# Expert weight refills in the routed feed-forward loop: reuse codes in the job table, semaphore credits in place of dummy transfers, and a new refill order

A Trainium2 kernel in raw Bass, reviewed for correctness before it was run.

## The reference

~~~python
import jax, jax.numpy as jnp
from jax import lax
import numpy as np
D_MODEL = 1024
BATCH = 1
SEQ = 512
DEPTH = 1
HGRN_HEADS = 8
HGRN_DK = 128
HGRN_DV = 128
HGRN_WIDTH = HGRN_HEADS * HGRN_DK
HGRN_CHUNK = 64
CONV_CH = D_MODEL // 2
CONV_WIDTH = 31
N_EXPERTS = 16
N_GROUPS = 4
EXPERTS_PER_GROUP = N_EXPERTS // N_GROUPS
TOP_K = 2
EXPERT_FF = 512
IN_COLS = 4 * HGRN_WIDTH + 2 * CONV_CH + 2 * D_MODEL
EPS = 1e-6
kernel_name = "hgrn2_conformer_gated_moe_adaln"
def _rmsnorm(x, g):
    xf = x.astype(jnp.float32)
    y = xf * lax.rsqrt(jnp.mean(xf * xf, axis=-1, keepdims=True) + EPS)
    return (y * g.astype(jnp.float32)).astype(x.dtype)
def _layernorm(x, g, b):
    xf = x.astype(jnp.float32)
    mu = jnp.mean(xf, axis=-1, keepdims=True)
    var = jnp.mean(jnp.square(xf - mu), axis=-1, keepdims=True)
    y = (xf - mu) * lax.rsqrt(var + EPS)
    return (y * g.astype(jnp.float32) + b.astype(jnp.float32)).astype(x.dtype)
def _modulate(h, shift, scale):
    return h * (1.0 + scale[:, None, :]) + shift[:, None, :]
def _hgrn2_chunkwise(q, k, v, log_f):
    B, S, H, DK = q.shape
    DV = v.shape[-1]
    N, C = S // HGRN_CHUNK, HGRN_CHUNK
    def to_chunks(t):
        return t.astype(jnp.float32).reshape(B, N, C, H, t.shape[-1]).transpose(1, 0, 3, 2, 4)
    qc, kc, vc = to_chunks(q), to_chunks(k), to_chunks(v)
    bc = jnp.cumsum(to_chunks(log_f), axis=-2)
    causal = jnp.tril(jnp.ones((C, C), dtype=bool))[:, :, None]
    def step(state, inp):
        q_, k_, v_, b_ = inp
        diff = b_[:, :, :, None, :] - b_[:, :, None, :, :]
        decay = jnp.where(causal, jnp.exp(jnp.where(causal, diff, 0.0)), 0.0)
        scores = jnp.einsum('bhtk,bhsk,bhtsk->bhts', q_, k_, decay)
        o_intra = jnp.einsum('bhts,bhsv->bhtv', scores, v_)
        o_inter = jnp.einsum('bhtk,bhkv->bhtv', q_ * jnp.exp(b_), state)
        b_last = b_[:, :, -1, :]
        k_dec = k_ * jnp.exp(b_last[:, :, None, :] - b_)
        new_state = jnp.exp(b_last)[..., None] * state + jnp.einsum('bhsk,bhsv->bhkv', k_dec, v_)
        return new_state, o_intra + o_inter
    state0 = jnp.zeros((B, H, DK, DV), jnp.float32)
    _, out = lax.scan(step, state0, (qc, kc, vc, bc))
    return out.transpose(1, 0, 3, 2, 4).reshape(B, S, H, DV).astype(v.dtype)
def _token_mixer(h, w_in, lb, onorm_g, w_o_hgrn, conv_w, conv_b, ln_g, ln_b, w_o_conv, w_out):
    B, S, _ = h.shape
    proj = h @ w_in
    cuts = [HGRN_WIDTH, 2 * HGRN_WIDTH, 3 * HGRN_WIDTH, 4 * HGRN_WIDTH,
            4 * HGRN_WIDTH + CONV_CH, 4 * HGRN_WIDTH + 2 * CONV_CH,
            4 * HGRN_WIDTH + 2 * CONV_CH + D_MODEL]
    q, fz, i, og, ca, cb, gate_a, gate_b = jnp.split(proj, cuts, axis=-1)
    f = lb + (1.0 - lb) * jax.nn.sigmoid(fz.astype(jnp.float32))
    log_f = jnp.log(f)
    k = (1.0 - f).astype(h.dtype)
    hs = (B, S, HGRN_HEADS, HGRN_DK)
    o = _hgrn2_chunkwise((q * (HGRN_DK ** -0.5)).reshape(hs), k.reshape(hs),
                         jax.nn.silu(i).reshape(B, S, HGRN_HEADS, HGRN_DV), log_f.reshape(hs))
    o = _rmsnorm(o, onorm_g).reshape(B, S, HGRN_HEADS * HGRN_DV) * jax.nn.silu(og)
    y_a = o @ w_o_hgrn
    u = ca * jax.nn.sigmoid(cb)
    kern = conv_w.astype(u.dtype).reshape(CONV_WIDTH, 1, CONV_CH)
    u = lax.conv_general_dilated(u, kern, window_strides=(1,), padding=[(CONV_WIDTH - 1, 0)],
                                 dimension_numbers=('NWC', 'WIO', 'NWC'),
                                 feature_group_count=CONV_CH) + conv_b
    u = jax.nn.silu(_layernorm(u, ln_g, ln_b))
    y_b = u @ w_o_conv
    merged = jax.nn.sigmoid(gate_a) * y_a + jax.nn.sigmoid(gate_b) * y_b
    return merged @ w_out
def _moe(h, w_router, router_bias, w_gate, w_up, w_down):
    B, S, D = h.shape
    T = B * S
    hf = h.reshape(T, D)
    scores = jax.nn.sigmoid((hf @ w_router).astype(jnp.float32))
    sel = scores + router_bias.astype(jnp.float32)
    grp = sel.reshape(T, N_GROUPS, EXPERTS_PER_GROUP)
    group_score = lax.top_k(grp, 2)[0].sum(-1)
    g_idx = jnp.argmax(group_score, axis=-1)
    in_grp = jnp.take_along_axis(grp, g_idx[:, None, None], axis=1)[:, 0]
    _, loc = lax.top_k(in_grp, TOP_K)
    e_idx = g_idx[:, None] * EXPERTS_PER_GROUP + loc
    w = jnp.take_along_axis(scores, e_idx, axis=1)
    w = w / jnp.sum(w, axis=-1, keepdims=True)
    comb = jnp.einsum('tk,tke->te', w, jax.nn.one_hot(e_idx, N_EXPERTS, dtype=jnp.float32)).astype(h.dtype)
    y = jnp.zeros_like(hf)
    for e in range(N_EXPERTS):
        a = jax.nn.silu(hf @ w_gate[e]) * (hf @ w_up[e])
        y = y + comb[:, e:e + 1] * (a @ w_down[e])
    return y.reshape(B, S, D)
def setup_inputs(seed: int = 0) -> dict:
    key = jax.random.key(seed)
    ks = jax.random.split(key, 24)
    f32 = jnp.float32
    def nrm(k, shape, scale):
        return jax.random.normal(k, shape, f32) * scale
    H_DV = HGRN_HEADS * HGRN_DV
    return {
        "x": nrm(ks[0], (BATCH, SEQ, D_MODEL), 1.0),
        "c": nrm(ks[1], (BATCH, D_MODEL), 1.0),
        "w_ada": nrm(ks[2], (DEPTH, D_MODEL, 6 * D_MODEL), 0.5 * D_MODEL ** -0.5),
        "b_ada": nrm(ks[3], (DEPTH, 6 * D_MODEL), 0.02),
        "norm_mix_g": 1.0 + nrm(ks[4], (DEPTH, D_MODEL), 0.02),
        "w_in": nrm(ks[5], (DEPTH, D_MODEL, IN_COLS), D_MODEL ** -0.5),
        "hgrn_lb_logits": nrm(ks[6], (DEPTH, HGRN_WIDTH), 0.5),
        "hgrn_onorm_g": 1.0 + nrm(ks[7], (DEPTH, HGRN_HEADS, HGRN_DV), 0.02),
        "w_o_hgrn": nrm(ks[8], (DEPTH, H_DV, D_MODEL), H_DV ** -0.5),
        "conv_w": nrm(ks[9], (DEPTH, CONV_WIDTH, CONV_CH), CONV_WIDTH ** -0.5),
        "conv_b": nrm(ks[10], (DEPTH, CONV_CH), 0.02),
        "conv_ln_g": 1.0 + nrm(ks[11], (DEPTH, CONV_CH), 0.02),
        "conv_ln_b": nrm(ks[12], (DEPTH, CONV_CH), 0.02),
        "w_o_conv": nrm(ks[13], (DEPTH, CONV_CH, D_MODEL), CONV_CH ** -0.5),
        "w_out": nrm(ks[14], (DEPTH, D_MODEL, D_MODEL), D_MODEL ** -0.5),
        "norm_ffn_g": 1.0 + nrm(ks[15], (DEPTH, D_MODEL), 0.02),
        "w_router": nrm(ks[16], (D_MODEL, N_EXPERTS), D_MODEL ** -0.5),
        "router_bias": nrm(ks[17], (N_EXPERTS,), 0.01),
        "w_gate_e": nrm(ks[18], (DEPTH, N_EXPERTS, D_MODEL, EXPERT_FF), D_MODEL ** -0.5),
        "w_up_e": nrm(ks[19], (DEPTH, N_EXPERTS, D_MODEL, EXPERT_FF), D_MODEL ** -0.5),
        "w_down_e": nrm(ks[20], (DEPTH, N_EXPERTS, EXPERT_FF, D_MODEL), EXPERT_FF ** -0.5),
        "final_norm_g": 1.0 + nrm(ks[21], (D_MODEL,), 0.02),
    }
def reference(x, c, w_ada, b_ada, norm_mix_g, w_in, hgrn_lb_logits, hgrn_onorm_g, w_o_hgrn,
              conv_w, conv_b, conv_ln_g, conv_ln_b, w_o_conv, w_out, norm_ffn_g,
              w_router, router_bias, w_gate_e, w_up_e, w_down_e, final_norm_g):
    p = jax.nn.softmax(hgrn_lb_logits.astype(jnp.float32), axis=0)
    lower_bounds = jnp.cumsum(p, axis=0) - p[0:1]
    c_act = jax.nn.silu(c)
    for l in range(DEPTH):
        mod = c_act @ w_ada[l] + b_ada[l]
        sh1, sc1, g1, sh2, sc2, g2 = jnp.split(mod, 6, axis=-1)
        h = _modulate(_rmsnorm(x, norm_mix_g[l]), sh1, sc1)
        x = x + g1[:, None, :] * _token_mixer(h, w_in[l], lower_bounds[l], hgrn_onorm_g[l], w_o_hgrn[l],
                                              conv_w[l], conv_b[l], conv_ln_g[l], conv_ln_b[l],
                                              w_o_conv[l], w_out[l])
        h = _modulate(_rmsnorm(x, norm_ffn_g[l]), sh2, sc2)
        x = x + g2[:, None, :] * _moe(h, w_router, router_bias, w_gate_e[l], w_up_e[l], w_down_e[l])
    return _rmsnorm(x, final_norm_g)
_drawn_inputs = setup_inputs
def setup_inputs(seed=0):
    import zlib
    import numpy as np
    out = dict(_drawn_inputs(seed))
    spreads = {}
    factors = {'norm_mix_g': 4.899,
     'hgrn_onorm_g': 22.958,
     'conv_b': 34.136,
     'conv_ln_g': 51.424,
     'conv_ln_b': 64.0,
     'final_norm_g': 7.608,
     'norm_ffn_g': 8.0,
     'router_bias': 8.0}
    for name, (base, spread) in spreads.items():
        noise = np.random.default_rng([zlib.crc32(name.encode()), seed]).standard_normal(out[name].shape)
        drawn = base * np.exp(spread * noise) if base else spread * noise
        out[name] = __import__('jax').numpy.asarray(drawn.astype(out[name].dtype))
    for name, factor in factors.items():
        out[name] = (out[name] * factor).astype(out[name].dtype)
    return out
~~~

## The kernel before

This version passed the check below.

Parts that the change does not touch are left out, as marked.

~~~python
from contextlib import ExitStack
import concourse.bass as bass
from concourse import mybir
import numpy as np
F32 = mybir.dt.float32
F32R = mybir.dt.float32r
I32 = mybir.dt.int32
ACT = mybir.ActivationFunctionType
ALU = mybir.AluOpType
AX = mybir.AxisListType
P = 128
T = 512
D = 1024
KT = D // P
TT = T // P
QH = 4
DK = 128
QSCALE = DK ** -0.5
CC = 512
CT = CC // P
CW = 31
PADW = CW - 1
NE = 16
FF = 512
EPS = 1e-6
CHW = 256
NUNIT = QH * TT
NLEV = 7
LANES = 3
GT = 2
JS = P // GT
MAXR = 11
NPOS = LANES * MAXR
TBL = (4 * (NPOS + 1) + 31) // 32 * 32
DG_ = D // GT
FG = FF // GT
NPAIR = 2 * T
PADIDX = 1 << 14
ROUND = 1.5 * 2.0 ** 23
C_C, C_BADA, C_GMIX, C_LB, C_ON = 0, 8, 24, 32, 40
C_CW, C_CB, C_LG, C_LB2, C_WR = 48, 48 + CT * CW, 52 + CT * CW, 56 + CT * CW, 60 + CT * CW
C_ALL = C_WR + KT * NE
K_ID, K_ONE, K_MD, K_MC, K_MV, K_TRI, K_IO = 0, 128, 256, 384, 512, 640, 768
K_W4, K_VAL = K_IO + P, K_IO + P + 4
K_ALL = K_VAL + 2 * TT
def plan():
    chunks = [("cb", i) for i in range(2)] + [("ca", i) for i in range(2)]
    for qd in range(2):
        chunks += [(k, 2 * qd + i) for k in ("fz", "q", "iv", "og") for i in range(2)]
    chunks += [("gb", i) for i in range(4)] + [("yb", i) for i in range(2)]
    for i in range(4):
        chunks += [("ga", i), ("ya", i)]
    chunks += [("wo", i) for i in range(4)]
    steps = []
    for n, (kind, i) in enumerate(chunks):
        for t in range(4 if kind == "yb" else 2):
            steps.append((kind, (4 if kind == "yb" else 2) * i + t, n, t))
    return chunks, steps
def trunk_kernel(nc, xT, x, cols, consts, masks, w_ada, b_ada_row, w_in, w_o_hgrn, w_o_conv,
                 w_out, router_bias, g_ffn, g_final, w_gate, w_up, w_down, h2_dram, y_dram,
                 out):
    chunks, steps = plan()
    at_step = {}
    for s, (kind, tile, _, _) in enumerate(steps):
        at_step[(kind, tile)] = s
    tmp_no = {}
    for s, (kind, tile, _, _) in enumerate(steps):
        if kind in ("iv", "og", "ga"):
            tmp_no[s] = len(tmp_no)
    sigs = [s for s, (kind, _, _, _) in enumerate(steps) if kind in ("iv", "og")]
    tmp_no2 = {s: n for n, s in enumerate(sigs)}
    ctx = ExitStack()
    with ctx:
# ... lines 74 to 80 left out
        def at(name, where, shape, dt=F32, plus=0):
            return nc.alloc_sbuf_tensor_at(name, shape, dt, offset=placed[where] + plus)
        for r, n in (("HT", 32768), ("WRAW", 16384), ("WS", 32768), ("F", 8192), ("K", 8192),
                     ("Q", 8192), ("V", 8192), ("TOT", 8192), ("OG", 8192), ("DG", 8192),
# ... lines 85 to 137 left out
        lgt = at("lgt", "RST", [P, T])
        sel = at("sel", "SMALL", [P, 3, NE], F32, 512)
        mod1 = at("mod1", "SMALL", [P, 16])
        cact = at("cact", "SMALL", [P, 8], F32, 64)
# ... lines 142 to 147 left out
        si = at("si", "SMALL", [P, 1], I32, 736)
        jobs_i = at("jobs_i", "TABLE", [P, NPOS + 1], I32)
        idx_s = at("idx_s", "TABLE", [P, NPOS], I32, TBL)
        idx_g = at("idx_g", "TABLE", [P, NPOS], I32, 2 * TBL)
        part = at("part", "SMALL", [P, 1], F32, 320)
        eps32 = at("eps32", "SMALL", [P, 1], F32, 384)
        ada_s = at("ada_s", "SMALL", [P, 8], F32, 352)
        rb_t = at("rb_t", "SMALL", [P, NE], F32, 768)
        spacer = [at(f"spacer{i}", "SMALL", [P, 1], F32, 832 + 32 * i) for i in range(2)]
        warm = at("warm", "SMALL", [P, 1], F32, 896)
# ... lines 158 to 177 left out
        proj = ctx.enter_context(nc.psum_tensor("proj", [P, 2, 512], F32))
        pp = ctx.enter_context(nc.psum_tensor("pp", [P, 1024], F32))
        ha = ctx.enter_context(nc.psum_tensor("ha", [P, 4, 512], F32))
# ... lines 181 to 187 left out
        sem = lambda name: ctx.enter_context(nc.semaphore(name))
# ... lines 189 to 319 left out
        def chunk_used(eng, n):
            eng.wait_ge(s_tile, last_step[n] + 1)
        def tblk(ap, m, half):
            return ap.rearrange("p (b two m) -> p b two m", two=2, m=m)[:, :, half, :]
        def flat(t):
            return t[:, :, :].rearrange("p h t -> p (h t)") if len(t.shape) == 3 else t[:, :]
        SLOT = {}
        def place(step, what):
# ... lines 328 to 336 left out
        O_NORM, O_SPLIT = {}, {}
# ... lines 338 to 343 left out
        POOL_SPLITS = [steps[at_step[z]][2] + 1 for z in (("gb", 6),)]
# ... lines 345 to 355 left out
        ADA_AT = [50, 52, 54, 55] + [q for q in range(at_step[("ga", 0)], at_step[("ya", 7)]) if q % 4 != 3]
        ADA_LOAD = {44: [0], 48: [1]}
# ... lines 358 to 363 left out
        def chunk_source(n):
# ... lines 365 to 368 left out
            if kind in o:
                return win[:, :, o[kind] + CHW * i:o[kind] + CHW * (i + 1)]
            if kind == "yb":
                return w_o_conv[0].rearrange("(k p) n -> p k n", p=P)[:, :, 512 * i:512 * (i + 1)]
            w = w_o_hgrn if kind == "ya" else w_out
            return w[0].rearrange("(k p) n -> p k n", p=P)[:, :, CHW * i:CHW * (i + 1)]
        def chunk_view(ap, n):
            return ap[:, n % 2, :].rearrange("p (k n) -> p k n", k=4 if chunks[n][0] == "yb" else 8)
        def expert_view(s, c):
            return ew[s][c][:, :].rearrange("p (k n) -> p k n", k=2 if c >= 4 else 4)
        def expert_load(eng, e, s, c, part_=None):
            w, kk = (w_gate, 4) if c < 2 else (w_up, 4) if c < 4 else (w_down, 2)
            src = w[0].rearrange("e (k p) n -> p e k n", p=P)[:, bass.ds(e, 1), kk * (c % 2):kk * (c % 2) + kk, :]
            dst = ew[s][c][:, :].rearrange("p (o k n) -> p o k n", o=1, k=kk)
            if part_:
                dst, src = dst[0:1, :, 0:1, 0:part_], src[0:1, :, 0:1, 0:part_]
            eng.dma_start(dst, src).then_inc(s_er[s][c], 16)
        def last_round(eng):
            return eng.value_load(jobs_i[0:1, NPOS:NPOS + 1], min_val=5, max_val=MAXR - 1)
        NCH = len(chunks)
        @block.sync
        def _(sp):
# ... lines 391 to 409 left out
            for n in range(NCH):
# ... lines 411 to 416 left out
                if chunks[n] == ("wo", 1):
                    sp.wait_ge(s_ml, KT)
                    sp.dma_start(gffn[:, :], g_ffn.broadcast_to([P, D])).then_inc(s_gf, 16)
                if chunks[n] == ("wo", 2):
                    tile_ready(sp, at_step[("ga", 7)])
                    expert_load(sp, 0, 0, 0)
                    expert_load(sp, 0, 0, 1)
                if chunks[n] == ("wo", 0):
                    chunk_used(sp, n - 1)
                    sp.dma_start(x2_t[:, :, :], x.rearrange("(a p) d -> p a d", p=P)).then_inc(s_x, 16)
            expert_load(sp, 0, 0, 2)
            expert_load(sp, 0, 0, 3)
            sp.wait_ge(s_lo, NCH)
            expert_load(sp, 0, 0, 4)
            expert_load(sp, 0, 0, 5)
            sp.wait_ge(s_ar, 2)
            sp.wait_ge(s_aa, 16 * 4)
            for c in range(3):
                expert_load(sp, NE - 1, 1, c)
            tile_ready(sp, len(steps) - 1)
            for c in range(3, 6):
                expert_load(sp, NE - 1, 1, c)
            sp.wait_ge(s_xs, 4 * TT)
            for c in range(4):
                expert_load(sp, 1, 2, c)
            sp.wait_ge(s_lg, TT)
            for c in (4, 5):
                expert_load(sp, 1, 2, c)
            sp.wait_ge(s_jb, 1)
            last = last_round(sp)
            with sp.Fori(1, last + 1) as r:
                now = [sp.value_load(jobs_i[0:1, bass.ds(r + MAXR * s, 1)], min_val=0, max_val=NE - 1) for s in range(LANES)]
                old = [sp.value_load(jobs_i[0:1, bass.ds(r + (MAXR * s - 1), 1)], min_val=0, max_val=NE - 1) for s in range(LANES)]
                for s, cs in ((0, (0, 1, 2, 3)), (1, (0, 1, 2, 3)), (0, (4, 5)), (2, (0, 1, 2, 3)), (1, (4, 5)), (2, (4, 5))):
                    with sp.If(now[s] == old[s]):
                        for c in cs:
                            sp.wait_ge(s_gt if c < 2 else s_up if c < 4 else s_dn, r * LANES + (s - LANES + 1))
                            expert_load(sp, now[s], s, c, 16)
                    with sp.Else():
                        for c in cs:
                            sp.wait_ge(s_gt if c < 2 else s_up if c < 4 else s_dn, r * LANES + (s - LANES + 1))
                            expert_load(sp, now[s], s, c)
            sp.wait_ge(s_ys, last * (16 * LANES) + (16 * LANES + 16))
            for tt in range(TT):
                sp.dma_start(fin[tt][:, :, :], y_dram.rearrange("(c a p) d -> a p c d", c=2, p=P)[tt]).then_inc(s_fl[tt], 16)
            for tt in range(TT):
                sp.wait_ge(s_fo, tt + 1)
                sp.dma_start(out[P * tt:P * (tt + 1), :], fin[tt][:, 0, :]).then_inc(s_out, 16)
            sp.wait_ge(s_out, 16 * TT)
        @block.tensor
        def _(pe):
            def mm3(outap, a_hi, a_lo, b_hi, b_lo, first, last):
                pe.matmul(outap, a_hi, b_hi, start=first, stop=False)
                pe.matmul(outap, a_hi, b_lo, start=False, stop=False)
                return pe.matmul(outap, a_lo, b_hi, start=False, stop=last)
            def busy(bank, count):
                for _ in range(count):
                    pe.matmul(bank[:, 0:P], ident, ident, start=True, stop=True)
            pe.wait_ge(s_par, 16 * 2)
            def ada_rows(b, h):
                pe.wait_ge(s_ada[2 * b + h], 16)
                for j in range(4):
                    mm = pe.matmul(ha[32 * j:32 * j + 32, b, :], cact32[:, 4 * h + j, :], ada_w[2 * b + h][:, j, :],
                                   start=(h == 0), stop=(h == 1))
                if h:
                    mm.then_inc(s_ao, 1)
            def ada_columns(b):
                pe.wait_ge(s_ac, b + 1)
                if b == 0:
                    pe.wait_ge(s_sq0, 1)
                elif b >= 2:
                    pe.wait_ge(s_md, 2)
# ... lines 489 to 535 left out
            def level(qd, l):
                if l == 0:
# ... lines 538 to 545 left out
                    mm.then_inc(s_lvl, 1)
                    return
                m = 1 << (l - 1)
                pe.wait_ge(s_st, 8 * qd + l)
# ... lines 550 to 631 left out
            for s, (kind, tile, n, t) in enumerate(steps):
# ... lines 633 to 639 left out
                if kind in ("iv", "wo"):
                    a_hi, a_lo = (h_hi, h_lo) if kind == "iv" else (m_hi, m_lo)
                    for j in range(2):
                        tk = slice(P * (2 * t + j), P * (2 * t + j) + P)
                        for k in range(KT):
                            if kind == "wo" and tile == 0 and j == 0:
                                pe.wait_ge(s_ml, k + 1)
                            mm = mm3(bank[:, CHW * j:CHW * (j + 1)], a_hi[:, k, tk], a_lo[:, k, tk],
# ... lines 648 to 684 left out
            def logits(tt):
# ... lines 686 to 688 left out
                for h in range(2):
                    for j in range(4):
                        kb = 4 * h + j
                        c0 = C_WR + NE * (kb if j < 3 else kb - 1)
                        mm = pe.matmul(logit_ps[tt][32 * j:32 * j + 32, :], cols_t[:, c0:c0 + 32],
                                       h2T[:, kb, P * tt:P * tt + P], start=(h == 0), stop=(h == 1))
# ... lines 695 to 705 left out
            for tt in range(TT):
                pe.wait_ge(s_lc, tt + 1)
                mm = pe.matmul(pp[:, 512 + NE * tt:512 + NE * tt + NE], lgt[:, P * tt:P * tt + P], sel[:, 2, :],
                               start=True, stop=True)
            mm.then_inc(s_sT, 1)
            busy(ha[:, 3, :], 19)
            pe.wait_ge(s_dv, 1)
            pe.matmul(pp[:, 576:640], tri, rt[:, 20, :], start=True, stop=False)
            pe.wait_ge(s_cu, 2)
            pe.matmul(pp[:, 592:640], ones, rt[:, 25, 0:48], start=False, stop=True)
            pe.matmul(pp[:, 640:656], ones, rt[:, 25, 48:64], start=True, stop=True).then_inc(s_rk, 1)
            pe.wait_ge(s_p1, 1)
            for tt in range(TT):
# ... lines 719 to 722 left out
            def table():
                pe.wait_ge(s_oh1, 1)
                pe.wait_ge(s_oj, 1)
                for c in range(2 * TT):
                    for i in range(GT):
                        mm = pe.matmul(pp[JS * i:JS * i + JS, 704:704 + NPOS], slot1[:, c, :], job1[:, c, :],
                                       start=(c == 0), stop=(c == 2 * TT - 1))
                mm.then_inc(s_ix, 1)
# ... lines 731 to 739 left out
            def ff_half(r, s, c, out_ps):
                pe.wait_ge(s_er[s][c], r * 16 + 16)
                w = expert_view(s, c)
                for k in range(4):
                    kb = 4 * (c % 2) + k
                    j_, c_ = kb // (KT // GT), kb % (KT // GT)
                    for i in range(GT):
                        mm = pe.matmul(out_ps[JS * i:JS * i + JS, 0:FG], heT[:, c_, JS * j_:JS * j_ + JS],
                                       w[:, k, FG * i:FG * i + FG], start=(kb == 0), stop=(kb == KT - 1))
                return mm
            def gate(j, r, s, first=False):
                pe.wait_ge(s_he, j + 1)
                if not first:
                    pe.wait_ge(s_sg, j)
                ff_half(r, s, 0, proj[:, 0, :])
                ff_half(r, s, 1, proj[:, 0, :]).then_inc(s_gt, 1)
            def up(j, r, s, first=False):
                if not first:
                    pe.wait_ge(s_a, j)
                ff_half(r, s, 2, proj[:, 1, :])
                ff_half(r, s, 3, proj[:, 1, :]).then_inc(s_up, 1)
            def act_t(j, first=False):
                pe.wait_ge(s_a, j + 1)
                if not first:
                    pe.wait_ge(s_at, j)
                for c in range(4 // GT):
                    mm = pe.transpose(ha[:, 0, P * c:P * c + P], a_t[:, P * c:P * c + P], ident)
                mm.then_inc(s_ad, 1)
            def down(j, r, s, first=False):
                pe.wait_ge(s_at, j + 1)
                if not first:
                    pe.wait_ge(s_y, j)
                for c in (4, 5):
                    pe.wait_ge(s_er[s][c], r * 16 + 16)
                    w = expert_view(s, c)
                    for k in range(2):
                        fb = 2 * (c - 4) + k
                        i_, c_ = fb // (4 // GT), fb % (4 // GT)
                        for i in range(GT):
                            mm = pe.matmul(ha[JS * i:JS * i + JS, 1, 0:DG_], aT[:, c_, JS * i_:JS * i_ + JS],
                                           w[:, k, DG_ * i:DG_ * i + DG_], start=(fb == 0), stop=(fb == 3))
                mm.then_inc(s_dn, 1)
            def lane(j, r, s, back, first=False, second=False):
                gate(j, r, s, first)
                if not first:
                    act_t(j - 1, second)
                up(j, r, s, first)
                tokens(j + 1)
                if not first:
                    down(j - 1, back, (s - 1) % LANES, second)
            tokens(0, True)
            table()
            for s in range(LANES):
                lane(s, 0, s, 0, s == 0, s == 1)
            last = last_round(pe)
            with pe.Fori(1, last + 1) as r:
                for s in range(LANES):
                    lane(r * LANES + s, r, s, r if s else r - 1)
            act_t(last * LANES + (LANES - 1))
            down(last * LANES + (LANES - 1), last, LANES - 1)
        def raw_ready(eng, n):
            eng.wait_ge(s_raw[n % 2], 16 * (n // 2 + 1))
        @block.scalar
        def _(act):
# ... lines 804 to 974 left out
            act.wait_ge(s_sT, 1)
            act.activation(rt[:, 0, :], pp[:, 512:576], ACT.Sigmoid).then_inc(s_sc, 1)
            load_table(ACT.Silu, 4)
            def silu(j, first=False):
                act.wait_ge(s_gt, j + 1)
                if not first:
                    act.wait_ge(s_a, j)
                act.activation(sg_t[:, :], proj[:, 0, 0:FG], ACT.Silu).then_inc(s_sg, 1)
            def tokens_out(j, first=False):
                act.wait_ge(s_xp, j + 1)
                if not first:
                    act.wait_ge(s_up, j)
                act.activation(heT[:, :, :].rearrange("p c n -> p (c n)"), pp[:, 0:DG_], ACT.Copy).then_inc(s_he, 1)
            act.wait_ge(s_fr1, 1)
# ... lines 989 to 1010 left out
        def _(dve):
# ... lines 1012 to 1014 left out
            for i in range(GT):
                dve.memset(part[JS * i:JS * i + JS, :], float(i - GT)).then_inc(s_pt, 1)
            dve.wait_ge(s_par, 16 * 2)
            dve.tensor_tensor(lbc[:, 0:8], cols_t[:, C_LB:C_LB + 8], cols_t[:, C_LB:C_LB + 8],
                              ALU.subtract).then_inc(s_lb, 1)
            dve.wait_ge(s_lb, 1)
            dve.tensor_scalar(lbc[:, 8:16], lbc[:, 0:8], 1.0, None, ALU.add).then_inc(s_lb, 1)
            dve.wait_ge(s_lb, 2)
            dve.tensor_tensor(lbc[:, 0:8], lbc[:, 8:16], lbc[:, 8:16], ALU.subtract).then_inc(s_lb, 1)
# ... lines 1024 to 1094 left out
            def evacuate(s, kind, tile, n, t):
# ... lines 1096 to 1147 left out
                elif kind == "wo":
# ... lines 1149 to 1168 left out
                    for old in range(4) if tile == 3 else (tile,) if tile > 3 else ():
                        dve.wait_ge(s_x2d, old + 1)
                        c1 = CHW * (old // 2)
                        ts = slice(2 * (old % 2), 2 * (old % 2) + 2)
# ... lines 1173 to 1292 left out
            for s, (kind, tile, n, t) in enumerate(steps):
                if t == 0 and 1 < n + 1 < gn and n + 1 not in POOL_SPLITS:
                    split_lo(n + 1)
                if s - 1 in merged_steps[:-1]:
                    merged_lo(steps[s - 1][1])
                evacuate(s, kind, tile, n, t)
                if t == 0 and gn <= n + 1 < NCH:
                    split_lo(n + 1)
                for qd, h in O_NORM.get(s, ()):
# ... lines 1302 to 1312 left out
            dve.tensor_reduce(nst[:, 0:4], nsq[:, :, :], AX.X, ALU.add).then_inc(s_nr, 1)
            dve.wait_ge(s_xs, 4 * TT + 1)
            dve.reciprocal(nst[:, 4:8], nst[:, 4:8]).then_inc(s_n2, 1)
            dve.wait_ge(s_n2, 2)
            dve.wait_ge(s_xg, 8)
            for tt in range(TT):
                dve.scalar_tensor_tensor(h2_t[:, tt, :], h2_t[:, tt, :], nst[:, 4 + tt:5 + tt], rows[:, 1, :],
                                         ALU.mult, ALU.add).then_inc(s_h2, 1)
            n_r = [0]
            def go(ins):
                n_r[0] += 1
                ins.then_inc(s_r, 1)
            def settle():
                dve.wait_ge(s_r, n_r[0])
            def r(i, a=0, b=TT * NE):
                return rt[:, i, a:b]
            def four(ap):
                return ap.rearrange("p (g e) -> p g e", e=4)
            def col(ap):
                return ap.rearrange("p (g o) -> p g o", o=1)
            def tt_(o, a, b, op):
                go(dve.tensor_tensor(o, a, b, op))
            def by_tt(ap):
                return ap.rearrange("p (a e) -> p a e", a=TT)
            def largest(o, src):
                go(dve.tensor_reduce(o, src, AX.X, ALU.max))
            w4 = con_t[:, K_W4:K_W4 + 4].rearrange("p (o e) -> p o e", o=1)
            for tt in range(TT):
                dve.wait_ge(s_lg, tt + 1)
                dve.tensor_copy(lgt[:, P * tt:P * tt + P], logit_ps[tt]).then_inc(s_lc, 1)
            go(dve.memset(r(19, 0, 16), 0.0))
            dve.wait_ge(s_ys, 16)
            dve.wait_ge(s_sc, 1)
            tt_(by_tt(r(1)), by_tt(r(0)), rb_t[:, :].rearrange("p (o e) -> p o e", o=1).broadcast_to([P, TT, NE]), ALU.add)
            settle()
            v = four(r(1))
            pairs = r(1).rearrange("p (g two) -> p g two", two=2)
            mx, mn = r(2, 0, 32), r(2, 32, 64)
            tt_(col(mx), pairs[:, :, 0:1], pairs[:, :, 1:2], ALU.max)
            tt_(col(mn), pairs[:, :, 0:1], pairs[:, :, 1:2], ALU.min)
            settle()
            top_, low, mid, second = [r(3, 16 * a, 16 * a + 16) for a in range(4)]
            halves = lambda ap, i: ap.rearrange("p (g two) -> p g two", two=2)[:, :, i:i + 1]
            tt_(col(top_), halves(mx, 0), halves(mx, 1), ALU.max)
            tt_(col(low), halves(mx, 0), halves(mx, 1), ALU.min)
            tt_(col(mid), halves(mn, 0), halves(mn, 1), ALU.max)
            settle()
            tt_(second, low, mid, ALU.max)
            tt_(four(r(6)), v, col(top_).broadcast_to([P, 16, 4]), ALU.is_equal)
            settle()
            gs, geq, geqw, gone = [r(4, 16 * a, 16 * a + 16) for a in range(4)]
            tt_(gs, top_, second, ALU.add)
            tt_(four(r(7)), four(r(6)), w4.broadcast_to([P, 16, 4]), ALU.mult)
            tt_(four(r(9)), v, col(second).broadcast_to([P, 16, 4]), ALU.is_equal)
            settle()
            largest(r(5, 0, 4), four(gs))
            largest(r(5, 16, 32), four(r(7)))
            settle()
            tt_(four(geq), four(gs), col(r(5, 0, 4)).broadcast_to([P, 4, 4]), ALU.is_equal)
            tt_(four(r(8)), four(r(7)), col(r(5, 16, 32)).broadcast_to([P, 16, 4]), ALU.is_equal)
            settle()
            tt_(four(geqw), four(geq), w4.broadcast_to([P, 4, 4]), ALU.mult)
# ... lines 1375 to 1378 left out
            settle()
            tt_(four(gone), four(geqw), col(r(5, 4, 8)).broadcast_to([P, 4, 4]), ALU.is_equal)
            largest(r(5, 32, 48), four(r(11)))
            settle()
            tt_(four(r(12)), four(r(11)), col(r(5, 32, 48)).broadcast_to([P, 16, 4]), ALU.is_equal)
            gsel = col(gone).broadcast_to([P, 16, 4])
            tt_(four(r(13)), four(r(8)), gsel, ALU.mult)
# ... lines 1386 to 1388 left out
            dve.tensor_tensor(r(20), r(13), r(14), ALU.add).then_inc(s_dv, 1)
            twice = lambda ap: ap.rearrange("p (o n) -> p o n", o=1).broadcast_to([P, 2, TT * NE])
            chosen = r(20)
            dve.wait_ge(s_dv, 1)
# ... lines 1393 to 1407 left out
            dve.scalar_tensor_tensor(place0[:, :, :], io[:, 0:JS].rearrange("p (o s) -> p o s", o=1).broadcast_to([P, TT, JS]),
                                     -1024.0, col(key).broadcast_to([P, TT, JS]), ALU.add, ALU.is_equal).then_inc(s_p1, 1)
            half_job = JS / 2 - 0.5
            go(dve.tensor_scalar(nb, cnt, 1.0, half_job, ALU.max, ALU.add))
            go(dve.tensor_scalar(div, rank, -half_job, 1.0 / JS, ALU.add, ALU.mult))
            settle()
            go(dve.tensor_scalar(nb, nb, 1.0 / JS, ROUND, ALU.mult, ALU.add))
            go(dve.tensor_scalar(div, div, ROUND, None, ALU.add))
            settle()
            go(dve.tensor_scalar(nb, nb, -ROUND, None, ALU.add))
            go(dve.tensor_scalar(div, div, -ROUND, None, ALU.add))
            settle()
            go(dve.tensor_tensor_scan(incl, nb, r(19, 0, 16), 0.0, ALU.add, ALU.add))
            go(dve.scalar_tensor_tensor(slot, div, float(-JS), rank, ALU.mult, ALU.add))
            settle()
            steps_r = io[:, 0:MAXR]
            njobs = incl[:, NE - 1:NE]
            n_rounds, behind, third, first = [r(27, a, a + 1) for a in range(4)]
            ids = rt[:, 28, 0:NPOS]
            ide = rt[:, 29, 0:NPOS]
            off_ = rt[:, 30, 0:MAXR]
            skip = rt[:, 31, 0:MAXR]
            lane_ = lambda ap, s: ap[:, MAXR * s:MAXR * (s + 1)]
            tt_(start, incl, nb, ALU.subtract)
            tt_(rt[:, 25:27, :], twice(slot), rt[:, 13:15, :], ALU.mult)
            go(dve.scalar_tensor_tensor(off_, steps_r, 3.0, njobs.broadcast_to([P, MAXR]), ALU.mult, ALU.is_lt))
            go(dve.tensor_scalar(behind, njobs, -1.0, None, ALU.add))
            settle()
            start_b = start.rearrange("p (o e) -> p o e", o=1)
            tt_(by_tt(job), by_tt(div), start_b.broadcast_to([P, TT, NE]), ALU.add)
            go(dve.tensor_reduce(r(18, 0, 8), rt[:, 25:27, :].rearrange("p c (a e) -> p (c a) e", e=NE), AX.X, ALU.add))
            go(dve.tensor_reduce(n_rounds, off_, AX.X, ALU.add))
            go(dve.scalar_tensor_tensor(lane_(ids, 1), steps_r, -1.0, behind.broadcast_to([P, MAXR]), ALU.mult, ALU.add))
            settle()
            tt_(rt[:, 15:17, :], twice(job), rt[:, 13:15, :], ALU.mult)
            go(dve.scalar_tensor_tensor(third, n_rounds, -2.0, njobs, ALU.mult, ALU.add))
            tt_(first, n_rounds, start[:, 1:2], ALU.min)
            dve.tensor_tensor(slot1[:, :, :], io[:, 0:JS].rearrange("p (o s) -> p o s", o=1).broadcast_to([P, 2 * TT, JS]),
                              col(r(18, 0, 8)).broadcast_to([P, 2 * TT, JS]), ALU.is_equal).then_inc(s_oh1, 1)
            settle()
            go(dve.tensor_reduce(r(18, 8, 16), rt[:, 15:17, :].rearrange("p c (a e) -> p (c a) e", e=NE), AX.X, ALU.add))
            go(dve.tensor_scalar(lane_(ids, 2), steps_r, first, None, ALU.add))
            go(dve.scalar_tensor_tensor(off_, steps_r, 1.0, third.broadcast_to([P, MAXR]), ALU.mult, ALU.is_ge))
            go(dve.tensor_scalar(skip, steps_r, first, third, ALU.is_ge, ALU.mult))
            settle()
            tt_(lane_(ide, 2), lane_(ids, 2), off_, ALU.subtract)
            tt_(lane_(ids, 0), steps_r, skip, ALU.add)
            settle()
            go(dve.scalar_tensor_tensor(lane_(ids, 2), off_, 64.0, lane_(ids, 2), ALU.mult, ALU.add))
            go(dve.tensor_copy(ide[:, 0:2 * MAXR], ids[:, 0:2 * MAXR]))
            settle()
            tt_(job1[:, :, :], ids.rearrange("p (o j) -> p o j", o=1).broadcast_to([P, 2 * TT, NPOS]),
                col(r(18, 8, 16)).broadcast_to([P, 2 * TT, NPOS]), ALU.is_equal)
            settle()
            dve.tensor_tensor(job1[:, :, :], job1[:, :, :], col(con_t[:, K_VAL:K_VAL + 2 * TT]).broadcast_to([P, 2 * TT, NPOS]),
                              ALU.mult).then_inc(s_oj, 1)
            ge = rt[:, 2:12, :].rearrange("p a b -> p (a b)")[:, 0:NPOS * NE].rearrange("p (j e) -> p j e", e=NE)
            tt_(ge, ide.rearrange("p (j o) -> p j o", o=1).broadcast_to([P, NPOS, NE]),
                start_b.broadcast_to([P, NPOS, NE]), ALU.is_ge)
            settle()
            go(dve.tensor_reduce(rt[:, 12, 0:NPOS], ge, AX.X, ALU.add))
            settle()
            go(dve.tensor_scalar(jobs_i[:, 0:NPOS], rt[:, 12, 0:NPOS], -1.0, None, ALU.add))
            go(dve.tensor_scalar(jobs_i[:, NPOS:NPOS + 1], n_rounds, -1.0, None, ALU.add))
            settle()
            dve.memset(nst[:, 1:2], 0.0).then_inc(s_jb, 1)
            tt_(rt[:, 15:17, :], twice(r(0)), rt[:, 13:15, :], ALU.mult)
            settle()
            go(dve.tensor_reduce(wsel[:, :, :].rearrange("p a b -> p (a b)"),
                                 rt[:, 15:17, :].rearrange("p c (a e) -> p (c a) e", e=NE), AX.X, ALU.add))
            settle()
            tt_(r(18, 16, 20), wsel[:, 0, :], wsel[:, 1, :], ALU.add)
            settle()
            go(dve.reciprocal(r(18, 20, 24), r(18, 16, 20)))
            settle()
            tt_(wsel[:, 0, :], wsel[:, 0, :], r(18, 20, 24), ALU.mult)
            tt_(wsel[:, 1, :], wsel[:, 1, :], r(18, 20, 24), ALU.mult)
            dve.wait_ge(s_ix, 1)
            table = pp[:, 704:704 + NPOS]
            go(dve.tensor_scalar(rt[:, 10, 0:NPOS], table, 0.0, float(PADIDX), ALU.is_equal, ALU.mult))
            go(dve.scalar_tensor_tensor(rt[:, 11, 0:NPOS], table, float(GT), part[:, 0:1].broadcast_to([P, NPOS]),
                                        ALU.mult, ALU.add))
            settle()
            tt_(idx_s[:, :], rt[:, 10, 0:NPOS], rt[:, 11, 0:NPOS], ALU.add)
            settle()
            dve.tensor_single_scalar(idx_g[:, :], idx_s[:, :], GT * T - 1, ALU.bitwise_and).then_inc(s_ig, 1)
            for i in range(1, GT):
                tk = slice(JS * i, JS * i + JS)
                go(dve.tensor_copy(rows[tk, 3, 0:DG_], rows[tk, 3, DG_ * i:DG_ * i + DG_]))
            settle()
            def product(j, first=False):
                dve.wait_ge(s_sg, j + 1)
                dve.wait_ge(s_up, j + 1)
                if not first:
                    dve.wait_ge(s_ad, j)
                dve.tensor_tensor(a_t[:, :], proj[:, 1, 0:FG], sg_t[:, :], ALU.mult).then_inc(s_a, 1)
            def act_out(j, first=False):
                dve.wait_ge(s_ad, j + 1)
                if not first:
                    dve.wait_ge(s_dn, j)
                dve.tensor_copy(aT[:, :, :].rearrange("p c n -> p (c n)"), ha[:, 0, 0:FG]).then_inc(s_at, 1)
            def y_out(j):
                dve.wait_ge(s_dn, j + 1)
                dve.wait_ge(s_ys, j * 16 + 16)
                dve.tensor_tensor(y_sb[:, :], ha[:, 1, 0:DG_], rows[:, 3, 0:DG_], ALU.mult).then_inc(s_y, 1)
            def lane(j, first=False, second=False):
                if not first:
                    act_out(j - 1, second)
                product(j, first)
                if not first:
                    y_out(j - 1)
            for s in range(LANES):
                lane(s, s == 0, s == 1)
            last = last_round(dve)
            with dve.Fori(1, last + 1) as rr:
                for s in range(LANES):
                    lane(rr * LANES + s)
            act_out(last * LANES + (LANES - 1))
            y_out(last * LANES + (LANES - 1))
            dve.wait_ge(s_gl, 16)
            for tt in range(TT + 1):
# ... lines 1529 to 1544 left out
        def _(pool):
            pool.dma_start(rb_t[:, :], router_bias.broadcast_to([P, NE])).then_inc(s_ys, 16)
            def totals(qd):
                pool.wait_ge(s_fd, 4 * qd + 4)
# ... lines 1549 to 1563 left out
            for s, (kind, tile, n, t) in enumerate(steps):
                if t == 0 and n + 1 in POOL_SPLITS:
                    split_lo(n + 1)
                if kind == "fz":
# ... lines 1568 to 1574 left out
                for what in SLOT.get(s, ()):
                    if what[0] == "lev" and what[2] > 0:
                        qd, l = what[1], what[2]
                        m = 1 << (l - 1)
# ... lines 1579 to 1596 left out
            def gather(j, at_, first=False):
                pool.wait_ge(s_xp, j)
                if not first:
                    pool.wait_ge(s_g, j * 16 - 16)
                pool.tensor_copy(gi[:, :], idx_g[:, bass.ds(at_, 1)]).then_inc(s_gc, 1)
                pool.wait_ge(s_gc, j)
                pool.wait_ge(s_sp[0], j)
                pool.tensor_tensor(spacer[0][:, :], ones[:, 0:1], ones[:, 0:1], ALU.mult).then_inc(s_sp[0], 1)
                pool.indirect_dma_start(xg[:, :], None, h2_parts,
                                        bass.IndirectOffsetOnAxis(ap=gi[:, 0:1], axis=0)).then_inc(s_g, 16)
            def scatter(j, at_):
                pool.wait_ge(s_ys, j * 16 + 16)
                pool.tensor_copy(si[:, :], idx_s[:, bass.ds(at_, 1)]).then_inc(s_yc, 1)
                pool.wait_ge(s_yc, j + 1)
                pool.wait_ge(s_y, j + 1)
# ... lines 1612 to 1633 left out
            scatter(last * LANES + (LANES - 1), last + (LANES - 1) * MAXR)
            pool.wait_ge(s_g, last * (16 * LANES) + (16 * LANES + 16))
def kernel(**inputs):
    import concourse.bacc as _bacc
# ... lines 1638 to 1648 left out
    consts = np.concatenate([np.eye(P, dtype=np.float32), one, one / D, one / CC, one / DK,
                             np.triu(one, 1), np.tile(np.arange(P, dtype=np.float32), (P, 1)),
                             np.tile(np.array([4, 3, 2, 1], np.float32), (P, 1)),
# ... lines 1652 to 1670 left out
    for name, v in feed.items():
        v = np.ascontiguousarray(v)
        arrays[f"in_{name}"] = v
        args.append(nc.dram_tensor(f"in_{name}", v.shape, mybir.dt.from_np(v.dtype), kind="ExternalInput").ap())
    args.append(nc.dram_tensor("h2_rows", (T, D), F32, kind="Internal").ap())
    args.append(nc.dram_tensor("y_rows", (NPAIR, D), F32, kind="Internal").ap())
    args.append(nc.dram_tensor("out_0", (T, D), F32, kind="ExternalOutput").ap())
# ... lines 1678 to 1681 left out
~~~

## The change

When a lane's next job uses the expert already in its slot, the sync engine should move no bytes. The vector engine now adds `KEPT` to a job's table entry when its expert equals the one before it in the lane, and the sync engine answers such an entry with `sp.sem_inc(s_er[s][c], 16)` instead of a 16-element transfer. The down-weight refill of lane 2 moves to just after the next round's lane-0 gate/up refill, which matches the order in which the tensor engine frees the buffers. Round 0 of that refill is a bare credit, so the lane-2 down wait goes up by 16.

~~~diff
--- before.py
+++ after.py
@@ -36,8 +36,9 @@
 FG = FF // GT
 NPAIR = 2 * T
 PADIDX = 1 << 14
 ROUND = 1.5 * 2.0 ** 23
+KEPT = NE
 C_C, C_BADA, C_GMIX, C_LB, C_ON = 0, 8, 24, 32, 40
 C_CW, C_CB, C_LG, C_LB2, C_WR = 48, 48 + CT * CW, 52 + CT * CW, 56 + CT * CW, 60 + CT * CW
 C_ALL = C_WR + KT * NE
 K_ID, K_ONE, K_MD, K_MC, K_MV, K_TRI, K_IO = 0, 128, 256, 384, 512, 640, 768
@@ -443,20 +444,31 @@
             for c in (4, 5):
                 expert_load(sp, 1, 2, c)
             sp.wait_ge(s_jb, 1)
             last = last_round(sp)
+            def entry(r, s):
+                return sp.value_load(jobs_i[0:1, bass.ds(r + MAXR * s, 1)], min_val=0, max_val=KEPT + NE - 1)
+            def refill(s, cs, code, r):
+                done = [s_gt, s_gt, s_up, s_up, s_dn, s_dn]
+                first = s == 2 and cs == (4, 5)
+                with sp.If(code < KEPT):
+                    for c in cs:
+                        sp.wait_ge(done[c], r * LANES + (s - LANES + 1))
+                        expert_load(sp, code % NE, s, c)
+                with sp.Else():
+                    for c in cs:
+                        if not first:
+                            sp.wait_ge(done[c], r * LANES + (s - LANES + 1))
+                        sp.sem_inc(s_er[s][c], 16)
             with sp.Fori(1, last + 1) as r:
-                now = [sp.value_load(jobs_i[0:1, bass.ds(r + MAXR * s, 1)], min_val=0, max_val=NE - 1) for s in range(LANES)]
-                old = [sp.value_load(jobs_i[0:1, bass.ds(r + (MAXR * s - 1), 1)], min_val=0, max_val=NE - 1) for s in range(LANES)]
-                for s, cs in ((0, (0, 1, 2, 3)), (1, (0, 1, 2, 3)), (0, (4, 5)), (2, (0, 1, 2, 3)), (1, (4, 5)), (2, (4, 5))):
-                    with sp.If(now[s] == old[s]):
-                        for c in cs:
-                            sp.wait_ge(s_gt if c < 2 else s_up if c < 4 else s_dn, r * LANES + (s - LANES + 1))
-                            expert_load(sp, now[s], s, c, 16)
-                    with sp.Else():
-                        for c in cs:
-                            sp.wait_ge(s_gt if c < 2 else s_up if c < 4 else s_dn, r * LANES + (s - LANES + 1))
-                            expert_load(sp, now[s], s, c)
+                now = [entry(r, 0), entry(r, 1), entry(r, 2), entry(r - 1, 2)]
+                refill(0, (0, 1, 2, 3), now[0], r)
+                refill(2, (4, 5), now[3], r - 1)
+                refill(1, (0, 1, 2, 3), now[1], r)
+                refill(0, (4, 5), now[0], r)
+                refill(2, (0, 1, 2, 3), now[2], r)
+                refill(1, (4, 5), now[1], r)
+            refill(2, (4, 5), entry(last, 2), last)
             sp.wait_ge(s_ys, last * (16 * LANES) + (16 * LANES + 16))
             for tt in range(TT):
                 sp.dma_start(fin[tt][:, :, :], y_dram.rearrange("(c a p) d -> a p c d", c=2, p=P)[tt]).then_inc(s_fl[tt], 16)
             for tt in range(TT):
@@ -769,9 +781,9 @@
                 pe.wait_ge(s_at, j + 1)
                 if not first:
                     pe.wait_ge(s_y, j)
                 for c in (4, 5):
-                    pe.wait_ge(s_er[s][c], r * 16 + 16)
+                    pe.wait_ge(s_er[s][c], r * 16 + (32 if s == 2 else 16))
                     w = expert_view(s, c)
                     for k in range(2):
                         fb = 2 * (c - 4) + k
                         i_, c_ = fb // (4 // GT), fb % (4 // GT)
@@ -1339,9 +1351,11 @@
             w4 = con_t[:, K_W4:K_W4 + 4].rearrange("p (o e) -> p o e", o=1)
             for tt in range(TT):
                 dve.wait_ge(s_lg, tt + 1)
                 dve.tensor_copy(lgt[:, P * tt:P * tt + P], logit_ps[tt]).then_inc(s_lc, 1)
+            kept = rt[:, 19, 16:16 + NPOS]
             go(dve.memset(r(19, 0, 16), 0.0))
+            go(dve.memset(kept, 1.0))
             dve.wait_ge(s_ys, 16)
             dve.wait_ge(s_sc, 1)
             tt_(by_tt(r(1)), by_tt(r(0)), rb_t[:, :].rearrange("p (o e) -> p o e", o=1).broadcast_to([P, TT, NE]), ALU.add)
             settle()
@@ -1466,9 +1480,15 @@
                 start_b.broadcast_to([P, NPOS, NE]), ALU.is_ge)
             settle()
             go(dve.tensor_reduce(rt[:, 12, 0:NPOS], ge, AX.X, ALU.add))
             settle()
-            go(dve.tensor_scalar(jobs_i[:, 0:NPOS], rt[:, 12, 0:NPOS], -1.0, None, ALU.add))
+            by_lane = lambda ap: ap.rearrange("p (s r) -> p s r", s=LANES)
+            tt_(by_lane(kept)[:, :, 1:MAXR], by_lane(rt[:, 12, 0:NPOS])[:, :, 1:MAXR], by_lane(rt[:, 12, 0:NPOS])[:, :, 0:MAXR - 1],
+                ALU.is_equal)
+            settle()
+            go(dve.scalar_tensor_tensor(kept, kept, float(KEPT), rt[:, 12, 0:NPOS], ALU.mult, ALU.add))
+            settle()
+            go(dve.tensor_scalar(jobs_i[:, 0:NPOS], kept, -1.0, None, ALU.add))
             go(dve.tensor_scalar(jobs_i[:, NPOS:NPOS + 1], n_rounds, -1.0, None, ALU.add))
             settle()
             dve.memset(nst[:, 1:2], 0.0).then_inc(s_jb, 1)
             tt_(rt[:, 15:17, :], twice(r(0)), rt[:, 13:15, :], ALU.mult)
~~~

## The check

The check is the build for the chip, then a run in the instruction-level simulator with its race detector on. The run must end, and the outputs must be finite and agree with the reference within bounds. The ways it can end:

A. it passes
B. a data race: two accesses to the same memory (SBUF, PSUM or DRAM) that nothing orders, a PSUM bank conflict among them
C. a semaphore race: a wait that different increments can meet, or an increment or clear that is not ordered with a wait and can change what the wait sees
D. deadlock or hang: instructions wait on each other for ever, whether the build finds the cycle, the simulator stops, or the run times out
E. NaN or inf turns up in an output or on the way
F. wrong values: finite, but they differ from the reference by more than the check allows
G. a read of memory that was never written or still holds another tile's data, or an access out of bounds
H. the build refuses the kernel: no space, an operand or instruction that the hardware rules do not allow, or a check of the builder such as low-precision accumulation
I. the chip stops the program with an error

## The review, before the run

**Least trusted: the credit for lane 2, chunks 4 and 5.** `first = s == 2 and cs == (4, 5)` is a build-time fact that holds in every round. The kept branch of this refill therefore never waits on `s_dn`. For round 0 the skipped wait would be `s_dn >= 0`, which is harmless. For later rounds it was the only thing holding the credit behind the previous round's consumer.

Totals for `s_er[2][4]`:
- The initial load gives 16, and rounds 0..k give 16 each.
- The lane-2 down of round k waits for `r * 16 + 32`, which is 16k+32. The totals agree.

Order, with round 1 a real load and round 2 kept:
- After the initial load and the round-0 credit the semaphore holds 32.
- In trip 2 the round-1 load is issued. It should raise the value to 48 when it lands.
- PE's down of job 5 (round 1, lane 2) waits for 48.
- In trip 3, `refill(0, (0, 1, 2, 3), now[0], r)` waits for `s_up >= 7`, so up(6) has ended. The last `s_dn` wait, in trip 2, was for 5, so only jobs 0..4 are known to be down.
- PE's `lane(6)` runs gate(6), act_t(5), up(6), tokens(7), then down(5). Nothing orders the credit after down(5)'s wait.
- The credit takes 32 to 48 with the load possibly still in flight. PE may then read `ew[2][4]` while it is being written.

The wait for 48 can thus be met by either of two unordered increments, the DMA's or SP's. The Trainium skill's DMA page warns of the same arithmetic when two in-flight completions share one semaphore. The round-1 load is also queued behind round 2's lane-0 weights, so up(6) says nothing about its landing.

The same gap opens at round 0. The initial load and the round-0 credit are unordered, and a kept round 1 can supply the missing 16. It also occurs in the final `refill(2, (4, 5), entry(last, 2), last)`.

The data should reach it. 1024 pairs over 16 experts in jobs of 64 give many experts two consecutive jobs. The padded position at `third` also repeats the previous expert by construction.

**Other credits.** These keep `sp.wait_ge(done[c], ...)`. PE passes its `s_er` wait before raising `s_gt`, `s_up` or `s_dn`, so the earlier DMA increment precedes the credit. Safe.

**Real loads.** Every load waits for the last reader of its chunk, including lane 2 chunks 4 and 5 on `s_dn >= 3(r-1)`. No overwrite of a buffer in use.

**Deadlock.** The refill order follows PE: up(3r-3), down(3r-4), up(3r-2), down(3r-3), up(3r-1), down(3r-2). Each awaited job needs only refills issued earlier. The tail refill supplies round `last`. Safe.

**Table values.** `rt[:, 12]` lies in 1..16, so codes lie in 0..31, within `max_val=KEPT + NE - 1`. Position 0 of each lane keeps the memset 1.0, so round 0 always takes the credit branch. `jobs_i[NPOS]` is unchanged, so the other engines' trip counts hold.

**Scratch.** `kept` covers columns 16..48 of row 19, inside 64, and the zeros at 0..15 are untouched. Each dependent vector step has a `settle()`. Some row assignments are not shown, which leaves a small risk.

**Indices.** `entry(r - 1, 2)` starts at column 22 and `entry(last, 2)` ends at 32. In bounds.

**Builder.** `code % NE` and `sp.sem_inc` are new forms here; a refusal is possible but unlikely.

**Numerics.** The arithmetic is unchanged if the weights have landed.

Chances: A 16%, B 9%, C 62%, D 3%, E 1%, F 3%, G 1%, H 4%, I 1%.

Forecast: C.

## The result

The version failed with a semaphore race.

~~~text
SemaphoreRace: SP (I-419) increments semaphore 223:expert_lane2_chunk4_loaded from 96 to 112 and is not ordered after PE (I-4120)'s wait for it >= 96, which can be met by SP (I-411) (incremented it to 96) and also by this update: on hardware the wait may pass after either.
~~~

## The repair

A later version passed the same check. Against the failing version:

~~~diff
--- before.py
+++ after.py
@@ -443,26 +443,27 @@
             sp.wait_ge(s_lg, TT)
             for c in (4, 5):
                 expert_load(sp, 1, 2, c)
             sp.wait_ge(s_jb, 1)
             last = last_round(sp)
             def entry(r, s):
                 return sp.value_load(jobs_i[0:1, bass.ds(r + MAXR * s, 1)], min_val=0, max_val=KEPT + NE - 1)
             def refill(s, cs, code, r):
                 done = [s_gt, s_gt, s_up, s_up, s_dn, s_dn]
-                first = s == 2 and cs == (4, 5)
                 with sp.If(code < KEPT):
                     for c in cs:
                         sp.wait_ge(done[c], r * LANES + (s - LANES + 1))
                         expert_load(sp, code % NE, s, c)
                 with sp.Else():
                     for c in cs:
-                        if not first:
+                        if s == 2 and c >= 4:
+                            sp.wait_ge(s_gt, r * LANES + 2)
+                        else:
                             sp.wait_ge(done[c], r * LANES + (s - LANES + 1))
                         sp.sem_inc(s_er[s][c], 16)
             with sp.Fori(1, last + 1) as r:
                 now = [entry(r, 0), entry(r, 1), entry(r, 2), entry(r - 1, 2)]
                 refill(0, (0, 1, 2, 3), now[0], r)
                 refill(2, (4, 5), now[3], r - 1)
                 refill(1, (0, 1, 2, 3), now[1], r)
                 refill(0, (4, 5), now[0], r)
                 refill(2, (0, 1, 2, 3), now[2], r)
~~~

## Which parts matter

Each of these was run through the same check:

- only the part of the repair at lines 459 to 459 (from `if not first:`) of the failing version: passed the check

## Why

**The lines.** In the failing version's `refill`, `first = s == 2 and cs == (4, 5)` depends only on the call's constants. It is therefore true for that refill in every trip, not only in round 0. The kept branch then runs `if not first:` as false and executes `sp.sem_inc(s_er[s][c], 16)` for chunks 4 and 5 of lane 2 without any wait of its own.

**The values.** `s_er[2][4]` gets 16 from the initial load. The refill for each round then adds 16, so the refill for round k takes it to 16k+32.
- 96 is round 4's refill, made in trip 5 by `refill(2, (4, 5), now[3], r - 1)`.
- 112 is round 5's refill, made in trip 6, or in the tail call if `last` is 5.
- PE's wait is `r * 16 + (32 if s == 2 else 16)`. A wait for 96 is the down step of round 4, lane 2, which is job 14.

**The missing order.** PE's `lane(15)` runs `gate(15)`, `act_t(14)`, `up(15)`, `tokens(16)` and only then `down(14)`, which holds the wait for 96.
- If round 5's refill is in trip 6, SP has just passed the waits of `refill(0, (0, 1, 2, 3), now[0], r)`. The furthest is `s_up >= 16`, so `up(15)` is done, which in PE's order still lies before `down(14)`. If that refill is a kept one too, its waits are the same.
- SP's latest `s_dn` wait was for 14 in trip 5, which covers jobs 0 to 13.
- If round 5's refill is the tail call, the same `s_dn` wait and `s_up >= 15` are the latest. They do not cover `down(14)` either.

So nothing places the 96-to-112 credit after PE's wait for 96. If round 4's increment is late, round 5's credit can supply the missing 16, which is what the message states.

The load branch does not have this gap. It waits for `s_dn >= 3k` before round k's load, and that covers `down(3k-1)` and hence its wait.

**The repair.** The part at line 459 replaces `if not first:`. For lane 2, chunks 4 and 5, the credit now follows `sp.wait_ge(s_gt, r * LANES + 2)`. Here `r` is the round being refilled, so for round k it means `gate(3k+1)` has finished. PE runs `lane(3k)`, including `down(3k-1)`, before `gate(3k+1)`, so PE has already passed the wait that the credit could have met. For round 5 this is `s_gt >= 17`: `gate(16)` comes after `down(14)`.

That part alone passed the check. Deleting `first = s == 2 and cs == (4, 5)` only removes a name that is no longer used. The `else:` arm keeps the old wait for every other credit.

This is a cure and not a silencing. A credit for round k can no longer count toward round k-1's wait, so that wait needs its own increment.

The new wait cannot block. `gate(3k+1)` and the PE steps before it need weights of round k at the latest, lane 1's gate weights among them, which SP refilled in trip k or earlier, before the refill in question. For k = 0 they are initial loads.

**Not settled.** The message does not say whether the increment to 96 was a load or another credit. If the checker applies the same rule to every increment, a round-4 credit behind a round-3 load would have been reported first, which makes a load likely. The value of `last` is not shown. Whether restoring the `s_dn` wait in the kept branch would also pass was not run.

## On a chip

Yes, when a real load of lane 2's down weights is still in flight and the next round is a kept one: the bare 16 completes PE's count, and the matmul can read stale or half-written weights, giving wrong values with no error. This rests on the code's counts and on the Trainium skill's DMA page ("DMA: Bandwidth & Descriptors"), which says only the full increment means all data landed and reports stale reads when other increments fill the count. If every earlier load has landed, the extra credit does no harm; no chip run is shown.

## The review in hindsight

The forecast was C and the cause was the one reported. The deciding step was to read `first` as "a build-time fact that holds in every round", and then to ask what SP had last waited for when it gave the credit.

The review placed that wait against PE's `lane` order: `s_up >= 7` covers up(6), while down(5) still lies ahead. Its example used rounds 1 and 2 with a wait for 48. The tool met the same pattern three rounds later, with a wait for 96 in round 4 and the credit of round 5. The review also named the tail call as exposed.

Clearing the other credits because they keep `sp.wait_ge(done[c], ...)` was sound: the repair leaves those waits as they are. The clearance of the load branch, on its `s_dn` wait, also held.

## What to carry to other kernels

When a transfer is replaced by a bare semaphore increment, check that the credit still comes after the consumer's wait for the previous value; if nothing orders it, it can stand in for a load that has not landed. Take the last waits passed before the credit and find them in the consumer's program order: here `up(3k)` comes before `down(3k-1)`, too early, while `gate(3k+1)` comes after it. A flag meant for the first trip and set inside the run-time loop must depend on the trip; one computed there from call constants holds in every trip.
